# A change to a kernel

A Trainium2 kernel in raw Bass. Each change is traced through the code before it is run; then its result is given, and at the end why.

## The inputs

From the reference program:

~~~python
D_MODEL = 1024
BATCH = 1
SEQ = 1024
DEPTH = 2
N_MIXERS = 3
POOL_WINDOWS = (2, 4, 8, 16)
POOL_GROUPS = len(POOL_WINDOWS)
POOL_GROUP_DIM = D_MODEL // POOL_GROUPS
SGU_CHUNK = 128
SGU_WIDTH = D_MODEL
SGU_HEAD_DIM = 128
SGU_HEADS = SGU_WIDTH // SGU_HEAD_DIM
MLA_HEADS = 16
MLA_Q_LORA = 256
MLA_KV_LORA = 128
MLA_NOPE = 128
MLA_ROPE = 64
MLA_V = 128
ROPE_THETA = 10000.0
Q_BLOCK = 128
D_FF = 4 * D_MODEL
RMS_EPS = 1e-6
LN_EPS = 1e-5
MAX_POS_OFFSET = 4096
N_POOL_LAYERS = len(range(0, DEPTH, N_MIXERS))
N_SGU_LAYERS = len(range(1, DEPTH, N_MIXERS))
N_MLA_LAYERS = len(range(2, DEPTH, N_MIXERS))
DEPTH_2 = 1
GRID_W = 64
HEAD_DIM = 64
D_MIX = D_MODEL
A_HEADS = 8
A_KV_HEADS = 2
B_HEADS = 8
A_WIDTH = A_HEADS * HEAD_DIM
A_KV_WIDTH = A_KV_HEADS * HEAD_DIM
B_WIDTH = B_HEADS * HEAD_DIM
SPLITS = (A_WIDTH, A_KV_WIDTH, A_KV_WIDTH, A_WIDTH, B_WIDTH, B_WIDTH, B_WIDTH, B_WIDTH)
D_IN = sum(SPLITS)
AXIS_DIM = HEAD_DIM // 2
ROPE_PAIRS = AXIS_DIM // 2
def setup_inputs(seed=0):
    out = dict(first_inputs(seed))
    for name, value in second_inputs(seed + 1).items():
        if name != "x":
            out[name + "_2"] = value
    return out
def setup_inputs(seed=0):
    import zlib
    import numpy as np
    out = dict(_drawn_inputs(seed))
    spreads = {}
    factors = {'sgu_ln_g': 4.222,
     'sgu_ln_b': 8.0,
     'sgu_b_s': 2.808,
     'norm_gain_2': 8.0,
     'q_norm_a_2': 8.0,
     'k_norm_a_2': 8.0,
     'na_rpb_2': 35.89,
     'final_norm_gain_2': 7.776}
    for name, (base, spread) in spreads.items():
        noise = np.random.default_rng([zlib.crc32(name.encode()), seed]).standard_normal(out[name].shape)
        drawn = base * np.exp(spread * noise) if base else spread * noise
        out[name] = __import__('jax').numpy.asarray(drawn.astype(out[name].dtype))
    for name, factor in factors.items():
        out[name] = (out[name] * factor).astype(out[name].dtype)
    return out
~~~

## The kernel

This version passes the check below. Parts that the changes do not touch are left out, as marked.

~~~python
import concourse.bass as bass
import numpy as np
from concourse import mybir
F32 = mybir.dt.float32
F32R = mybir.dt.float32r
ALU = mybir.AluOpType
ACT = mybir.ActivationFunctionType
AX_X = mybir.AxisListType.X
P = 128
S = 1024
D = 1024
KT = D // P
NH = 2
H = S // NH
F = 4 * D
UC = 256
UNIT = KT * UC
CHUNKS = F // UC
FT = UC // P
MODS = 6 * KT
STAGES = 4
A_BANKS, D_BANKS = 2, 4
WINDOWS = (2, 4, 8, 16)
HD = 64
QT = S // P
GRID = 64
# ... lines 27 to 62 left out
    def add(self, **more):
        for name, k in more.items():
            self.n[name] += k
# ... lines 66 to 85 left out
def reach(eng, sem, count):
    if not isinstance(count, int) or count > 0:
        eng.wait_ge(sem, count)
def build(nc, x_in, cols_in, const_in, ada_w, pool_w, sgu_in, sgu_ws, sgu_bs, sgu_out, w1, w2,
          rope_in, mask_in, w_in2, rpb, w_out2, out):
    top = [(nc.sbuf_base + 31) // 32 * 32]
    def sb(name, shape, dt=F32, at=None):
        size = 4 * int(np.prod(shape[1:]))
        where = top[0] if at is None else at
        if at is None:
            top[0] += (size + 31) // 32 * 32
        assert where + size <= nc.sbuf_usable_end, name
        return nc.alloc_sbuf_tensor_at(name, shape, dt, offset=where)
    cols = sb("cols", [P, NCOLS])
    const = sb("const", [P, NCONST])
    ones = sb("ones", [P, P])
    epsc = sb("epsc", [P, 3])
    root = sb("root", [P, 1])
    c_act = sb("c_act", [P, KT])
    mod = sb("mod", [P, 2, MODS])
    gain = sb("gain", [P, 5, KT])
    pg = sb("pg", [P, KT])
    std = sb("std", [P, 4])
    std1 = sb("std1", [P, NH, 4])
# ... lines 110 to 113 left out
    X = sb("X", [P, KT, S])
    h_at = top[0]
    Hhi = sb("Hhi", [P, KT, S], F32R)
    Hlo = sb("Hlo", [P, KT, S], F32R)
    m_at = top[0]
    Mhi = sb("Mhi", [P, 2, FT, S], F32R)
    Mlo = sb("Mlo", [P, 2, FT, S], F32R)
    Whi = sb("Whi", [P, 2, UNIT], F32R)
    Wlo = sb("Wlo", [P, 2, UNIT], F32R)
    stage = sb("stage", [P, STAGES, UNIT])
    t_at = top[0]
# ... lines 125 to 129 left out
    acc_at = top[0] = t_at + 16 * S
    acc = sb("acc", [P, D])
    SUM2 = sb("SUM2", [P, H], at=m_at)
    Vhi = sb("Vhi", [P, 2, KT, P], F32R, at=t_at)
    Vlo = sb("Vlo", [P, 2, KT, P], F32R, at=t_at + 4 * 2 * S)
    ws = sb("ws", [P, KT, P], at=acc_at)
    bs = sb("bs", [P, KT, P])
    WShi = sb("WShi", [P, 2, P], F32R)
    WSlo = sb("WSlo", [P, 2, P], F32R)
    V = sb("V", [P, KT, D], at=m_at)
    bstat = sb("bstat", [P, KT, 2, 6], at=t_at)
# ... lines 141 to 159 stand in the diff
    QX = nc.dram_tensor("q_heads", (2, 16, HD, S), F32).ap()
    KX = nc.dram_tensor("k_heads", (2, 12, HD, S), F32).ap()
    VX = nc.dram_tensor("v_heads", (12, S, 2, HD), F32).ap()
    NF, NI = 14 * GRID, 9 * GRID
    BX = nc.dram_tensor("position_bias", (8, P, NF + NI), F32).ap()
    OH = sb("OH", [P, SLOTS, H], F32R, at=m_at)
    OL = sb("OL", [P, SLOTS, H], F32R, at=m_at + 4 * SLOTS * H)
    TA3 = sb("TA3", [P, 3, H], at=x_at + 20 * S)
    rope = sb("rope", [P, 2, S], at=acc_at)
# ... lines 169 to 183 left out
    PE_ = sb("probs", [P, 2, S], at=t_at)
# ... lines 185 to 193 left out
    PS_ALL = nc.alloc_psum_tensor("banks", [P, 8, H], F32)
    A, Dn, B6, B7 = PS_ALL[:, 0:2, :], PS_ALL[:, 2:6, :], PS_ALL[:, 6, :], PS_ALL[:, 7, :]
    SB_, TP, OB = PS_ALL[:, 0:4, :], PS_ALL[:, 4:6, :], PS_ALL[:, 6:8, :]
    def col(name):
        a, b = COLS[name]
        return cols[:, a:b]
    def con(name):
        a, b = CONST[name]
        return const[:, a:b]
    def half(hf):
        return slice(hf * H, (hf + 1) * H)
    def stats(hf):
        return (B6, A[:, 1, :])[hf]
    def pair_of(hf, v):
        return stats(hf)[:, 0:8].rearrange("p (t v) -> p v t", v=2)[:, v, :]
# ... lines 209 to 212 left out
    def adds(order, i):
        return sum(1 <= tile(order, n)[1] < KT - 1 for n in range(i + 1))
    def complete(order, hf):
# ... lines 216 to 225 stand in the diff
    cols_loaded, const_loaded = sem("cols_loaded"), sem("const_loaded")
    x_loaded = [sem(f"x_loaded{k}") for k in range(KT)]
    stage_in = [sem(f"stage_filled{i}") for i in range(STAGES)]
    unit_done = sem("unit_done")
    w_hi = sem("weight_hi")
    a_ready, a_free = sem("a_ready"), sem("a_free")
    d_ready, d_free = sem("d_ready"), sem("d_free")
    tb_ready = sem("tb_ready")
    ta_ready = sem("ta_ready")
    hi_done, lo_done = sem("hi_done"), sem("lo_done")
    sq_done, sum_done, stat_done = sem("square_done"), sem("sum_done"), sem("stat_done")
    g_sq_ready = sem("g_sq_ready")
    std_ready, both_ready, std1_ready = sem("std_ready"), sem("both_ready"), sem("std1_ready")
    x_rescaled = sem("x_rescaled")
    r1_own, r1_ready = sem("r1_own"), sem("r1_ready")
# ... lines 241 to 250 stand in the diff
    ws_loaded, ws_masked, bs_ready = sem("ws_loaded"), sem("ws_masked"), sem("bs_ready")
    x_stored, x_back, x_back_first = sem("x_stored"), sem("x_back"), sem("x_back_first")
    bs_own, row_sum = sem("bs_own"), sem("row_sum")
# ... lines 254 to 272 left out
    po_ready, out_done = sem("pooled_ready"), sem("out_done")
    def src_in(w, c):
        return w.rearrange("(k p) n -> p k n", p=P)[:, :, bass.ds(c * UC, UC)]
    def src_w2(l, c):
        return w2[l].rearrange("(q p) n -> p q n", p=P)[:, bass.ds(c * FT, FT), :]
    def src_ada(l, cc, q):
        return ada_w[l].rearrange("(k p) n -> p k n", p=P)[:, 2 * q:2 * q + 2, bass.ds(cc * D, D)]
# ... lines 280 to 297 left out
    def walk(eng, parts):
        do = {**dict.fromkeys(STEPS, nothing), **parts}
        T = Tally()
        def ada(l, cc, q):
            do["ada"](T, l, cc, q)
            T.add(u=1, ada=1)
        def mods(l, cc):
            do["mods"](T, l, cc)
            T.add(mod=1)
        def split(src, kind=None):
# ... lines 308 to 332 left out
        def count_norm(dual=False):
            T.add(q=2 * KT, s=0 if dual else 12, st=2 * KT if dual else 4, n=2)
        do["start"](T)
# ... lines 336 to 342 stand in the diff
                step("up", nxt, A4, par, first)
            def down(par, nxt, ahead=4):
                step("down", nxt, D16, mod[:, l, 5 * KT:6 * KT], par, ahead)
            def passes(first, count, with_ada):
                def body(i):
                    for half_pass in range(2):
                        c = 2 * (i + first) + half_pass
                        if with_ada:
                            ada(1, i, 2 * half_pass)
# ... lines 352 to 377 left out
        T.add(sp=1)
# ... lines 379 to 396 left out
        T.add(h=2 * KT)
# ... lines 398 to 405 left out
        T.add(sp=1)
        norm(4)
        ahead = [src_in(w_in2, c) for c in range(1, 13)] + [src_in(w_out2, c) for c in range(4)] + [LOADED] * 2
        for T.lead in range(2):
            do["ahead"](T, ahead[T.lead])
        T.lead = 2
# ... lines 412 to 416 left out
        T.add(c=-1)
        do["v_a"](T)
        T.add(a=2)
        do["vals"](T, 0, P, P)
        stores("vals", 0, P, P)
        T.add(c=1, d=8, o=8, ol=8)
# ... lines 423 to 443 left out
        T.add(h=2 * KT)
# ... lines 445 to 448 left out
        T.add(x=2 * KT)
# ... lines 450 to 452 left out
    def load_head(eng, T, kind, i, e, what, ahead=0):
# ... lines 454 to 470 left out
        if what == "q":
            src = QX[:, bass.ds(head, 1), :, :].rearrange("s h p n -> s (h p) n")
        else:
            src = KX["kh kl".split().index(what), bass.ds(kv, 1), :, :].broadcast_to([2, HD, S])
        for s in range(2):
            eng.dma_start(buffer[s * HD:(s + 1) * HD, e, :].bitcast(F32), src[s]).then_inc(qk_loaded[e], 16)
# ... lines 477 to 479 left out
    with block:
        @block.sync
        def _(sync):
            def load(T, src):
                if src is LOADED:
                    return
                s = (T.n["u"] + T.lead) % STAGES
                reach(sync, unit_done, T("u", 1 - STAGES + T.lead))
                sync.dma_start(stage[:, s, :].rearrange("p (a n) -> p a n", a=src.shape[1]),
                               src).then_inc(stage_in[s], 16)
            def start(T):
                sync.dma_start(cols[:], cols_in).then_inc(cols_loaded, 16)
            def opening(T):
                for k in range(KT):
# ... lines 494 to 506 stand in the diff
            def spill(T):
                if T("sp") == 1:
                    sync.wait_ge(x_back_first, 16 * FT)
                    sync.wait_ge(x_back, 16 * (KT - FT))
                for k in range(KT):
                    sync.wait_ge(d_free, T("d", KT + k + 1 - 16))
                    sync.dma_start(x_saved[k * P:(k + 1) * P, :], X[:, k, :]).then_inc(x_stored, 16)
            def spatial(T):
                sync.wait_ge(unit_done, T("u"))
                sync.wait_ge(mod_done, T("mod"))
# ... lines 517 to 519 left out
            def resplit(T):
                sync.wait_ge(x_stored, 16 * KT * T("sp"))
                for k in range(KT):
                    sync.wait_ge(lo_done, T("h", KT + k + 1))
                    sync.dma_start(X[:, k, :], x_saved[k * P:(k + 1) * P, :]).then_inc(x_back_first if k < FT else x_back, 16)
            def store(T, i, n_dma, lo, pairs):
# ... lines 526 to 528 left out
                for dst, src in pairs:
                    sync.dma_start(dst, src).then_inc(slot_stored[(T.n["o"] + i) % SLOTS], 16)
# ... lines 531 to 583 left out
            def position_bias(h):
                for par in range(2):
                    for row, n, at in ((1 - par, 14, 0), (3 - par, 9, NF)):
                        src = bass.AP(rpb.tensor, (h * 15 + row) * 127 + 63, [[127, n], [-1, GRID], [1, GRID]])
# ... lines 588 to 597 left out
            def finish(T):
                sync.wait_ge(d_free, T("d"))
                for hf in range(NH):
                    for k in range(KT):
                        reach(sync, x_scaled, T("x", KT * hf + k + 1 - 16))
                        sync.dma_start(out[k * P:(k + 1) * P, half(hf)], X[:, k, half(hf)]).then_inc(out_done, 16)
                sync.wait_ge(out_done, 16 * KT * NH)
# ... lines 605 to 609 left out
        def _(pool):
            def start(T):
                nc.gpsimd.memset(ones[:], 1.0).then_inc(set_ready, 1)
                nc.gpsimd.memset(epsc[:, 0:1], EPS).then_inc(set_ready, 1)
                nc.gpsimd.memset(epsc[:, 1:2], LN_EPS).then_inc(set_ready, 1)
                nc.gpsimd.memset(epsc[:, 2:3], EPS * EPS).then_inc(set_ready, 1)
                nc.gpsimd.memset(PH[:, :, 0:PAD], 0.0).then_inc(set_ready, 1)
                nc.gpsimd.memset(PS[:, :, 0:PAD], 0.0).then_inc(set_ready, 1)
                pool.wait_ge(set_ready, 6)
# ... lines 619 to 622 left out
            def add_squares(T, order, i):
# ... lines 624 to 627 left out
                pool.wait_ge(sq_done, T("q", i + 1))
# ... lines 629 to 635 left out
            def constant_term():
                pool.wait_ge(const_loaded, 16)
                pool.wait_ge(own_window, 4)
                nc.gpsimd.tensor_tensor(window[:], window[:], con("invc")[:, 15:64:16], ALU.mult).then_inc(own_window, 1)
                pool.wait_ge(own_window, 5)
                nc.gpsimd.tensor_tensor(window[:], window[:], ones[:, 0:4], ALU.subtract).then_inc(own_window, 1)
                pool.wait_ge(own_window, 6)
                pool.wait_ge(mod_done, 1)
                nc.gpsimd.tensor_tensor(shift[:].rearrange("p (g d) -> p g d", d=2),
# ... lines 645 to 693 stand in the diff
            def down(T, gate, par, ahead, then=None):
                if then not in (None, 4):
                    for i in range(2 * KT):
# ... lines 697 to 700 left out
            def heads(T, what, j, nf):
                if T.n["r"] == 0:
                    pool.wait_ge(lo_done, T("h"))
# ... lines 704 to 711 left out
            def spatial(T):
                pool.wait_ge(ws_loaded, 32)
                for h in range(KT):
                    nc.gpsimd.tensor_tensor(ws[:, h, :], ws[:, h, :], con("tri"), ALU.mult).then_inc(ws_masked, 1)
            def scale(T, u, kind):
                pool.wait_ge(rd_done, T("v", u + 1))
                pool.sem_inc(sums_seen, 1)
                row = PE_[:, u % 2, 0:width(kind, u)]
# ... lines 720 to 778 left out
        def _(act):
            def start(T):
                act.wait_ge(cols_loaded, 16)
                nc.scalar.activation(c_act[:], col("c"), ACT.Silu).then_inc(c_ready, 1)
            def split(T, src):
# ... lines 784 to 787 left out
                nc.scalar.activation(Whi[:, T.n["w"] % 2, :], stage[:, s, :], ACT.Copy).then_inc(w_hi, 1)
            def square(T, order, i, dual=False, flip=0):
# ... lines 790 to 801 left out
                nc.scalar.activation(SQ[:, i % 2, :], X[:, k ^ flip, half(hf)], ACT.Square).then_inc(sq_done, 1)
            def deviation(T, order, hf, dual=False):
                act.wait_ge(set_ready, 6)
                act.wait_ge(stat_done, T("st", complete(order, hf) if dual else 2 * hf + 2))
                reach(act, rstd_own, T("n", hf))
                if dual:
                    nc.scalar.activation(std1[:, hf, :], pair_of(hf, 0), ACT.Sqrt, scale=1.0 / D,
                                         bias=epsc[:, 0:1]).then_inc(std1_ready, 1)
                    act.wait_ge(both_ready, hf + 1)
                source = both[:] if dual else stats(hf)[:, 0:4]
                nc.scalar.activation(std[:], source, ACT.Sqrt, scale=1.0 / D,
                                     bias=epsc[:, 2:3] if dual else epsc[:, 0:1]).then_inc(std_ready, 1)
            def norm_hi(T, which, n):
                hf, k = n // KT, n % KT
                shift = 0.0 if which == 4 else mod[:, which // 2, (which % 2) * 3 * KT + k:(which % 2) * 3 * KT + k + 1]
                act.wait_ge(tb_ready, T("b", n + 1))
                nc.scalar.activation(Hhi[:, k, half(hf)], NB[:, n % 4, :], ACT.Identity, bias=shift).then_inc(hi_done, 1)
            def completed(T, order, i, at, then):
                act.wait_ge(d_free, at)
                square(T, order, i, then == 4, 6 if then == 1 else 0)
                if order == "down":
                    if i == 10:
                        deviation(T, order, 0, then == 4)
# ... lines 825 to 843 stand in the diff
                act.wait_ge(row_ready, cc + 1)
                act.wait_ge(unit_done, 4 * cc + 4)
                for h in range(2):
                    nc.scalar.activation((rows[0:1, cc, half(h)] if cc < 2 else row2[0:1, 0, half(h)]),
                                         row_bank(cc, h), ACT.Copy).then_inc(row_copied, 1)
# ... lines 849 to 874 stand in the diff
                squares_of(T, 2)
                squares_of(T, 3)
            def squares_of(T, j):
                for i in range(4 * j, 4 * j + 4):
                    completed(T, "project", i, i + 1, 1)
            def norm(T, which, order):
# ... lines 881 to 891 left out
            def project(T, j, gate, first, then=None):
                if j == 0 and then is not None:
                    act.wait_ge(set_ready, 6)
# ... lines 895 to 898 left out
            def up(T, par, first):
                for hf in range(NH):
                    for f in range(FT):
                        i = hf * FT + f
                        act.wait_ge(a_ready, T("a", i + 1))
                        if first and i == 0:
                            act.wait_ge(lo_done, T("h"))
                        reach(act, ta_ready, T("t", i - 1))
                        nc.scalar.activation(TB[:, i % 2, :], A[:, i % 2, :], ACT.Relu).then_inc(a_free, 1)
                        act.wait_ge(a_free, T("a", i + 1))
                        act.wait_ge(lo_done, T("h", i - 1))
                        nc.scalar.activation(TA[:, i % 2, :], TB[:, i % 2, :], ACT.Square).then_inc(ta_ready, 1)
                        act.wait_ge(ta_ready, T("t", i + 1))
                        nc.scalar.activation(Mhi[:, par, f, half(hf)], TA[:, i % 2, :], ACT.Copy).then_inc(hi_done, 1)
            def values(T, j):
                for i in range(KT):
                    act.wait_ge(a_ready, T("a", i + 1))
                    nc.scalar.activation(V[:, i, j * UC:(j + 1) * UC], A[:, i % 2, 0:UC], ACT.Gelu).then_inc(a_free, 1)
# ... lines 917 to 978 left out
            def plain(T, what, head):
                for i in range(4):
                    slot = slot_for(T, i)
                    act.wait_ge(d_ready, T("d", i + 1))
                    nc.scalar.activation(OH[:, slot, :], Dn[:, i, :], ACT.Copy,
                                         scale=HD ** -0.5 if what == "q" else 1.0).then_inc(out_hi, 1)
# ... lines 985 to 1007 left out
            def probs_hi(T, u, kind):
                for g, first, m in banks(width(kind, u)):
# ... lines 1010 to 1012 left out
                    nc.scalar.activation(probs_t(PTh, u, kind, first, m), TP[:, g, 0:m * P]
                                         .rearrange("p (k q) -> p k q", q=P), ACT.Copy).then_inc(th_done, 1)
            def lower_half(T, g):
                act.wait_ge(o_ready, T("vg", g + 1))
                reach(act, os_done, T("vg", g - 1))
                nc.scalar.activation(OT[0:HD, g % 2, :], OB[HD:P, g % 2, :], ACT.Copy).then_inc(ot_done, 1)
# ... lines 1019 to 1039 left out
        def _(dve):
# ... lines 1041 to 1043 left out
                instruction.then_inc(dve_own, 1)
                dve.wait_ge(dve_own, own[0])
            def start(T):
                dve.wait_ge(c_ready, 1)
# ... lines 1048 to 1054 stand in the diff
                if q == 0:
                    nc.vector.tensor_scalar(out=acc[:], in0=stage[:, s, 0:D], scalar1=c_act[:, 0:1], scalar2=None,
                                            op0=ALU.mult).then_inc(ada_half, 1)
                else:
                    nc.vector.scalar_tensor_tensor(out=acc[:], in0=stage[:, s, 0:D], scalar=c_act[:, 2 * q:2 * q + 1],
                                                   in1=acc[:], op0=ALU.mult, op1=ALU.add).then_inc(ada_half, 1)
                dve.wait_ge(ada_half, T("ada", 1))
                nc.vector.scalar_tensor_tensor(out=acc[:], in0=stage[:, s, D:2 * D],
                                               scalar=c_act[:, 2 * q + 1:2 * q + 2], in1=acc[:], op0=ALU.mult,
                                               op1=ALU.add).then_inc(unit_done, 1)
# ... lines 1065 to 1071 stand in the diff
                if first == 0:
                    dve.wait_ge(w_hi, T("w", 1 + w - T.n["w"]))
                at = slice(first * UNIT // 2, after * UNIT // 2)
                ins = nc.vector.tensor_tensor(Wlo[:, w % 2, at], stage[:, u % STAGES, at],
                                              Whi[:, w % 2, at].bitcast(F32), ALU.subtract)
                if after == 2:
                    ins.then_inc(unit_done, 1)
            def make_gain(T, which):
                if which == 4:
# ... lines 1081 to 1084 left out
                    nc.vector.tensor_tensor(gain[:, 4, :], col("final_g"), col("gain2"), ALU.mult).then_inc(gain_ready, 1)
                    return
                l, sc = which // 2, (which % 2) * 3 * KT + KT
                dve.wait_ge(mod_done, T("mod"))
# ... lines 1089 to 1091 left out
            def invert(T, hf, dual=False):
# ... lines 1093 to 1102 left out
                dve.wait_ge(std_ready, T("n", hf + 1))
                reach(dve, rstd_ready, T("n", hf))
                nc.vector.reciprocal(rstd[:], std[:]).then_inc(rstd_own, 1)
            def opening(T):
# ... lines 1107 to 1122 stand in the diff
                dve.wait_ge(set_ready, 6)
                dve.wait_ge(tb_ready, 2 * n + 2)
                for j in range(group + 1):
                    chained(nc.vector.tensor_tensor(PS[:, j % 2, PAD:], last[:, PAD:],
                                                    last[:, PAD - reach_back:PAD + S - reach_back], ALU.add))
                    last, reach_back = PS[:, j % 2, :], 2 * reach_back
                chained(nc.vector.scalar_tensor_tensor(out=PO[:, k, :], in0=last[:, PAD:],
                                                       scalar=1.0 / WINDOWS[group], in1=PH[:, n % 2, PAD:],
                                                       op0=ALU.mult, op1=ALU.subtract))
                chained(nc.vector.tensor_tensor(PF[:], last[:, PAD:PAD + 16],
                                                con("invc")[:, group * 16:(group + 1) * 16], ALU.mult))
                nc.vector.tensor_tensor(PO[:, k, 0:16], PF[:], PH[:, n % 2, PAD:PAD + 16],
                                        ALU.subtract).then_inc(po_ready, 1)
            def first_mods(count, *columns):
# ... lines 1137 to 1168 stand in the diff
                    dve.wait_ge(d_ready, i + 1)
                    nc.vector.scalar_tensor_tensor(out=X[:, k, half(hf)], in0=Dn[:, i % D_BANKS, :],
                                                   scalar=pg[:, k:k + 1], in1=X[:, k, half(hf)],
                                                   op0=ALU.mult, op1=ALU.add).then_inc(d_free, 1)
            def split_lo(T, i, out_lo, out_hi):
                dve.wait_ge(hi_done, T("h", i + 1))
                nc.vector.tensor_tensor(out_lo, TA[:, i % 2, :], out_hi.bitcast(F32),
                                        ALU.subtract).then_inc(lo_done, 1)
            def norm_scaled(T, which, n):
# ... lines 1178 to 1182 left out
                nc.vector.scalar_tensor_tensor(out=NB[:, n % 4, :], in0=X[:, k, half(hf)],
                                               scalar=gain[:, which, k:k + 1], in1=(B7, Dn[:, 0, :])[hf],
                                               op0=ALU.mult, op1=ALU.mult).then_inc(tb_ready, 1)
            def norm_lo(T, which, n):
                hf, k = n // KT, n % KT
                shift = 0.0 if which == 4 else mod[:, which // 2, (which % 2) * 3 * KT + k:(which % 2) * 3 * KT + k + 1]
                dve.wait_ge(hi_done, T("h", n + 1))
                nc.vector.scalar_tensor_tensor(out=Hlo[:, k, half(hf)], in0=NB[:, n % 4, :], scalar=shift,
                                               in1=Hhi[:, k, half(hf)].bitcast(F32), op0=ALU.add,
                                               op1=ALU.subtract).then_inc(lo_done, 1)
# ... lines 1193 to 1233 left out
            def spatial(T):
                dve.wait_ge(ws_loaded, 32)
                dve.wait_ge(row_sum, 1)
                for h in range(KT):
                    bank = (B6, B7)[h // 4]
# ... lines 1239 to 1264 left out
            def mix(T, j):
                for h in range(2):
                    head = 2 * j + h
                    for hf in range(NH):
# ... lines 1269 to 1272 left out
                        bank = Dn[:, i % D_BANKS, :]
# ... lines 1274 to 1374 left out
            def row_maxima(T, u, kind, n):
# ... lines 1376 to 1379 left out
                else:
# ... lines 1381 to 1387 left out
                    bank = SB_[:, 2 * (u % 2):2 * (u % 2) + 2, :].rearrange("p b n -> p (b n)")[:, 0:n]
# ... lines 1389 to 1451 left out
        def _(pe):
            def product(out_bank, hi_lo_w, hi_lo_x, start, stop):
                (whi, wlo), (xhi, xlo) = hi_lo_w, hi_lo_x
                nc.tensor.matmul(out_bank, whi, xhi, start=start, stop=False)
                nc.tensor.matmul(out_bank, whi, xlo, start=False, stop=False)
                return nc.tensor.matmul(out_bank, wlo, xhi, start=False, stop=stop)
            def weights(T, at):
                c = T.n["c"] % 2
                return Whi[:, c, at:at + P], Wlo[:, c, at:at + P]
            def start(T):
                pe.wait_ge(set_ready, 6)
            def ada(T, l, cc, q):
                pass
# ... lines 1465 to 1471 stand in the diff
                ins.then_inc(ada_sum, 1)
            def stat(T, hf, squares, start, stop, weights=None):
                rhs = ones[:, 0:1] if weights is None else weights
                n = rhs.shape[-1]
                for t in range(4):
                    ins = nc.tensor.matmul(stats(hf)[:, n * t:n * t + n], squares[:, t * P:(t + 1) * P], rhs,
# ... lines 1478 to 1482 left out
            def eighth(T, order, hf):
                i = complete(order, hf) - 1
                pe.wait_ge(sq_done, T("q", i + 1))
                stat(T, hf, SQ[:, i % 2, :], False, True)
            def both_stats(T, i):
                hf, k = tile("down", i)
                pe.wait_ge(sq_done, T("q", i + 1))
                pe.wait_ge(g_sq_ready, 2)
                stat(T, hf, SQ[:, i % 2, :], k == 0, k == KT - 1, g_sq[:, k, :])
            def spread(T, hf, bank):
                pe.wait_ge(rstd_own, T("n", hf + 1))
                if T.n["n"] == 0:
                    pe.wait_ge(const_loaded, 16)
                along_columns(bank).then_inc(rstd_ready, 1)
# ... lines 1497 to 1514 left out
            def ada_rows(u):
                cc, q = u // 4, u % 4
                if u == 0:
                    pe.wait_ge(c_ready, 1)
                if u == 8:
                    pe.wait_ge(x_std, 2)
                pe.wait_ge(stage_in[u % STAGES], 16 * (u // STAGES + 1))
                for k in range(2):
                    for h in range(2):
                        ins = nc.tensor.matmul(row_bank(cc, h), c_act[:, 2 * q + k:2 * q + k + 1],
                                               stage[:, u % STAGES, k * D + h * H:k * D + (h + 1) * H],
                                               start=q + k == 0, stop=q + k == 4)
                        if q == 3 and k == 1 and h == 0:
# ... lines 1528 to 1554 stand in the diff
                    both_stats(T, 15)
                else:
                    first_seven(T, order, 1)
                    eighth(T, order, 1)
                if order == "project":
                    pe.wait_ge(tb_ready, T("b"))
                    spread(T, 0, B7)
                spread(T, 1, Dn[:, 0, :])
            def pool_group(T, j):
                g = 3 - j
                for i in range(4):
# ... lines 1566 to 1594 stand in the diff
                    for f in range(FT):
                        i = hf * FT + f
                        reach(pe, a_free, T("a", i - A_BANKS + 1))
                        for k in range(KT):
                            if first and f == 0:
                                pe.wait_ge(lo_done, T("h", hf * KT + k + 1 - 2 * KT))
                            ins = product(A[:, i % A_BANKS, :], weights(T, k * UC + f * P),
                                          (Hhi[:, k, half(hf)], Hlo[:, k, half(hf)]), k == 0, k == KT - 1)
                        ins.then_inc(a_ready, 1)
            def down(T, gate, par, ahead, then=None):
                pe.wait_ge(unit_done, T("uc"))
                for hf in range(NH):
                    for k in range(KT):
                        i = hf * KT + k
                        reach(pe, d_free, T("d", i - D_BANKS + 1))
                        for f in range(FT):
                            if i == 0:
                                pe.wait_ge(lo_done, T("h", -ahead))
# ... lines 1613 to 1617 left out
            def spatial(T):
                pe.wait_ge(ws_masked, KT)
                pe.wait_ge(tb_ready, T("b"))
# ... lines 1621 to 1623 left out
            def values(T, j):
                pe.wait_ge(unit_done, T("uc"))
                c = T.n["c"] % 2
                for i in range(KT):
                    reach(pe, a_free, T("a", i - A_BANKS + 1))
                    for k in range(KT):
                        if j == 0:
                            pe.wait_ge(lo_done, T("h", KT * (i // 4) + k + 1 - 2 * KT))
# ... lines 1632 to 1713 left out
                        ins = nc.tensor.matmul(B6[:, t * P:(t + 1) * P], HX[:, t, :], con("ident"),
                                               start=True, stop=True)
# ... lines 1716 to 1730 left out
            def vals(T, head, at, n):
                pe.wait_ge(unit_done, T("uc"))
                c = T.n["c"] % 2
                for i in range(QT):
# ... lines 1735 to 1742 left out
                    tok, bank = slice(i * P, (i + 1) * P), Dn[:, i % D_BANKS, 0:n]
# ... lines 1744 to 1749 left out
            def scores(T, u, kind, n, before):
# ... lines 1751 to 1758 left out
                for at in range(0, n, H):
                    m = min(H, n - at)
                    bank = SB_[:, 2 * (u % 2) + at // H, 0:m]
# ... lines 1762 to 1772 left out
                        ins = nc.tensor.transpose(TP[:, g, k * P:(k + 1) * P], PE_[:, u % 2, a:a + P], con("ident"))
# ... lines 1774 to 1813 left out
def constants():
    ident = np.eye(P, dtype=np.float32)
# ... lines 1816 to 1826 left out
def rope_tables():
    t = np.arange(S)
    inv = np.float32(10000.0) ** (-np.arange(16, dtype=np.float32) * np.float32(2.0 / 32))
    row = (t // GRID).astype(np.float32)[:, None] * inv
# ... lines 1831 to 1876 left out
~~~

## The check

Each version is built for the chip and then run in the instruction-level simulator with its race detector on. The run must end, and the outputs must be finite and agree with the reference within bounds. A version can fail by a data race, a semaphore race, a deadlock, NaN or inf, wrong values, a read of memory that it has not written, or a refusal by the build. The simulator fills memory that was never written with NaN and refuses most reads of bytes that still belong to an earlier tile.

## Change 1, to the kernel above

~~~diff
--- before.py
+++ after.py
@@ -141,19 +141,16 @@
     mv = sb("mv", [P, KT, 2])
     vstd = sb("vstd", [P, KT])
     vrs = sb("vrs", [P, KT])
-    PW = sb("PW", [P, UNIT], at=acc_at)
+    PW = sb("PW", [P, UNIT], at=m_at + 32 * S)
     PO = sb("PO", [P, KT, S], at=h_at + 4 * KT * S)
-    XSQ = sb("XSQ", [P, 2, S], at=t_at)
+    XSQ = sb("XSQ", [P, 4, S], at=t_at)
     PAD = 16
     PH = sb("PH", [P, 2, PAD + S], at=m_at + 4 * H)
     PS = sb("PS", [P, 2, PAD + S], at=m_at + 4 * H + 8 * (PAD + S))
-    PG = sb("PG", [P, 2, S], at=m_at + 4 * H + 16 * (PAD + S))
+    PG = sb("PG", [P, KT, S], at=h_at)
     PF = sb("PF", [P, 16], at=m_at + 4 * H + 24 * (PAD + S) )
-    RS = sb("RS", [P, 2, H], at=m_at + 27200)
-    C3 = sb("C3", [P, KT, D], at=h_at)
     w_at = m_at + 32 * S
     rows = sb("rows", [1, 2, D], at=w_at + 4 * UNIT)
-    acc3 = sb("acc3", [P, D], at=w_at + 12 * UNIT)
     row2 = sb("row2", [1, 1, D], at=w_at + 12 * UNIT + 4 * D)
     window = sb("window", [P, 4])
     shift = sb("shift", [P, KT])
@@ -216,10 +213,10 @@
         return KT * (hf + 1) if order == "down" else 14 + 2 * hf
     def pooled_tile(n):
         return KT - 2 - n // 2 * 2 + n % 2
-    def pool_columns(cc):
-        return A[:, cc == 2, cc * KT:cc * KT + KT]
+    def mod_columns(cc):
+        return Dn[:, 0, cc * KT:cc * KT + KT] if cc < 2 else A[:, 0, cc * KT:cc * KT + KT]
     def row_bank(cc, h):
-        return PS_ALL[0:1, (2 + 2 * cc if cc < 2 else 6) + h, :]
+        return PS_ALL[0:1, (2, 4, 0)[cc] + h, :]
     def half_of(r):
         return r % 4 // 2 if r < 8 else r - 8
     sem = nc.alloc_semaphore
@@ -241,10 +238,10 @@
     rstd_own, rstd_ready = sem("rstd_own"), sem("rstd_ready")
     x_sum, x_std, x_rstd = sem("x_sum"), sem("x_std"), sem("x_rstd")
     row_ready, row_copied = sem("row_ready"), sem("row_copied")
-    c3_loaded, c3_scaled, c3_added = sem("c3_loaded"), sem("c3_scaled"), sem("c3_added")
+    x_paired, x_spread = sem("x_paired"), sem("x_spread")
     own_window, shift_ready = sem("own_window"), sem("shift_ready")
-    pooled_g, po_tail = sem("pooled_scaled"), sem("pooled_tail")
-    pool_w_loaded, pool_w_split = sem("pool_w_loaded"), sem("pool_w_split")
+    pooled_g = sem("pooled_scaled")
+    pool_w_loaded = sem("pool_w_loaded")
     ada_half, ada_sum, mod_done = sem("ada_half"), sem("ada_sum"), sem("mod_done")
     dve_own, c_ready, set_ready = sem("dve_own"), sem("c_ready"), sem("set_ready")
     gain_ready = sem("gain_ready")
@@ -336,7 +333,7 @@
         do["opening"](T)
         T.add(q=KT)
         do["pool"](T)
-        T.add(u=17, ada=4, mod=3, w=2, c=1, b=16, h=KT, g=1, d=16)
+        T.add(u=21, ada=8, mod=4, w=2, c=1, b=16, g=1, d=16)
         T.n["un"] = T.n["u"]
         def mlp(l, ada_passes):
             def up(par, nxt, first=False):
@@ -494,13 +491,10 @@
                     sync.dma_start(X[:, k, :], x_in[k * P:(k + 1) * P, :]).then_inc(x_loaded[k], 16)
                 sync.dma_start(const[:], const_in).then_inc(const_loaded, 16)
             def pool(T):
-                for u in range(17):
-                    if u == 4:
-                        for q in range(4):
-                            sync.dma_start(C3[:, 2 * q:2 * q + 2, :], src_ada(0, 3, q)).then_inc(c3_loaded, 16)
+                for u in range(21):
                     if u == 8:
                         sync.dma_start(PW[:].rearrange("p (a n) -> p a n", a=KT), src_pool).then_inc(pool_w_loaded, 16)
-                    src = src_in(w1[0], 0) if u == 12 else src_ada(0, u // 4 if u < 12 else 4, (u - u // 13) % 4)
+                    src = src_in(w1[0], 0) if u == 12 else src_ada(0, (u - u // 13) // 4, (u - u // 13) % 4)
                     reach(sync, unit_done, u + 1 - STAGES)
                     sync.dma_start(stage[:, u % STAGES, :].rearrange("p (a n) -> p a n", a=src.shape[1]),
                                    src).then_inc(stage_in[u % STAGES], 16)
@@ -645,49 +639,15 @@
                                         mod[:, 0, 0:KT].rearrange("p (g d) -> p g d", d=2),
                                         window[:].rearrange("p (g d) -> p g d", d=1).broadcast_to([P, 4, 2]),
                                         ALU.mult).then_inc(shift_ready, 1)
-            def pool_weights_lo():
-                pool.wait_ge(pool_w_loaded, 16)
-                pool.wait_ge(w_hi, 1)
-                nc.gpsimd.tensor_tensor(Wlo[:, 0, :], PW[:], Whi[:, 0, :].bitcast(F32),
-                                        ALU.subtract).then_inc(pool_w_split, 1)
-            def first_weights_lo():
-                pool.wait_ge(unit_done, 12)
-                pool.wait_ge(w_hi, 2)
-                nc.gpsimd.tensor_tensor(Wlo[:, 1, :], stage[:, 12 % STAGES, :], Whi[:, 1, :].bitcast(F32),
-                                        ALU.subtract).then_inc(unit_done, 1)
-            def pooled_lo(n):
-                k = pooled_tile(n)
-                pool.wait_ge(hi_done, n + 1)
-                nc.gpsimd.tensor_tensor(Hlo[:, k, :], PG[:, n % 2, :], Hhi[:, k, :].bitcast(F32),
-                                        ALU.subtract).then_inc(lo_done, 1)
-            def pool_pairs(n):
-                k = pooled_tile(n)
-                x = PH[:, n % 2]
-                pool.wait_ge(tb_ready, 2 * n + 2)
-                nc.gpsimd.tensor_tensor(PO[:, k, 1:S], x[:, PAD:PAD + S - 1], x[:, PAD + 1:PAD + S],
-                                        ALU.subtract).then_inc(po_tail, 1)
-                nc.gpsimd.tensor_tensor(PO[:, k, 0:1], x[:, PAD:PAD + 1], x[:, PAD:PAD + 1],
-                                        ALU.subtract).then_inc(po_ready, 1)
             def opening(T):
-                for k in range(1, KT):
-                    pool.wait_ge(c3_scaled, k + 1)
-                    reach(pool, c3_added, k - 1)
-                    nc.gpsimd.tensor_tensor(acc3[:], C3[:, 0, :] if k == 1 else acc3[:], C3[:, k, :],
-                                            ALU.add).then_inc(c3_added, 1)
+                for m in range(4):
+                    pool.wait_ge(sq_done, 2 * m + 2)
+                    at = 2 * m % 4
+                    nc.gpsimd.tensor_tensor(XSQ[:, at, :], XSQ[:, at, :], XSQ[:, at + 1, :], ALU.add).then_inc(x_paired, 1)
             def pool_step(T):
                 constant_term()
-                pool_weights_lo()
-                for n in range(6):
-                    pooled_lo(n)
-                pool_pairs(6)
-                squares_of(T, 0)
-                pool_pairs(7)
-                pooled_lo(6)
-                squares_of(T, 1)
-                pooled_lo(7)
-                first_weights_lo()
-                squares_of(T, 2)
-                squares_of(T, 3)
+                for j in range(4):
+                    squares_of(T, j)
             def squares_of(T, j):
                 for i in range(4 * j, 4 * j + 4):
                     add_squares(T, "project", i)
@@ -825,19 +785,17 @@
                     if i >= 14:
                         norm_hi(T, then, i - 14)
             def opening(T):
+                act.wait_ge(set_ready, 6)
+                nc.scalar.activation(root[:], epsc[:, 0:1], ACT.Sqrt)
                 for k in range(KT):
                     act.wait_ge(x_loaded[k], 16)
-                    reach(act, x_sum, 2 * k - 2)
-                    nc.scalar.activation(XSQ[:, k % 2, :], X[:, k, :], ACT.Square).then_inc(sq_done, 1)
-                act.wait_ge(set_ready, 6)
+                    if k >= 4:
+                        act.wait_ge(x_sum, 2 * (k // 2) - 2)
+                    nc.scalar.activation(XSQ[:, k % 4, :], X[:, k, :], ACT.Square).then_inc(sq_done, 1)
                 for hf in range(NH):
-                    act.wait_ge(x_sum, 2 * KT - 1 + hf)
-                    nc.scalar.activation(RS[:, hf, :], (B7, B6)[hf], ACT.Sqrt, scale=1.0 / D,
+                    act.wait_ge(x_sum, 7 + hf)
+                    nc.scalar.activation(std1[:, hf, :], stats(hf)[:, 0:4], ACT.Sqrt, scale=1.0 / D,
                                          bias=epsc[:, 0:1]).then_inc(x_std, 1)
-                act.wait_ge(c3_loaded, 16 * 4)
-                for k in range(KT):
-                    nc.scalar.activation(C3[:, k, :], C3[:, k, :], ACT.Copy,
-                                         scale=c_act[:, k:k + 1]).then_inc(c3_scaled, 1)
                 copy_row(0)
                 copy_row(1)
             def copy_row(cc):
@@ -849,26 +807,18 @@
             def scaled(n):
                 k = pooled_tile(n)
                 act.wait_ge(po_ready, n + 1)
-                reach(act, po_tail, n - 5)
-                reach(act, lo_done, n - 1)
-                nc.scalar.activation(PG[:, n % 2, :], PO[:, k, :], ACT.Identity, scale=gain[:, 0, k:k + 1],
+                nc.scalar.activation(PG[:, k, :], PO[:, k, :], ACT.Identity, scale=gain[:, 0, k:k + 1],
                                      bias=shift[:, k:k + 1]).then_inc(pooled_g, 1)
-                act.wait_ge(pooled_g, n + 1)
-                nc.scalar.activation(Hhi[:, k, :], PG[:, n % 2, :], ACT.Copy).then_inc(hi_done, 1)
             def pool(T):
-                act.wait_ge(pool_w_loaded, 16)
-                nc.scalar.activation(Whi[:, 0, :], PW[:], ACT.Copy).then_inc(w_hi, 1)
                 act.wait_ge(gain_ready, 1)
                 act.wait_ge(shift_ready, 1)
-                act.wait_ge(c3_added, KT - 1)
-                for n in range(6):
-                    if n == 4:
-                        copy_row(2)
+                for n in range(5):
+                    scaled(n)
+                copy_row(2)
+                for n in range(5, KT):
                     scaled(n)
                 squares_of(T, 0)
-                scaled(6)
                 squares_of(T, 1)
-                scaled(7)
                 act.wait_ge(stage_in[12 % STAGES], 16 * (12 // STAGES + 1))
                 act.wait_ge(mod_done, 2)
                 nc.scalar.activation(Whi[:, 1, :], stage[:, 12 % STAGES, :], ACT.Copy).then_inc(w_hi, 1)
@@ -1048,7 +998,6 @@
             def ada(T, l, cc, q):
                 s = T.n["u"] % STAGES
                 if q == 0:
-                    dve.wait_ge(pool_w_split, 1)
                     reach(dve, ada_sum, T("mod"))
                 dve.wait_ge(stage_in[s], T.fill() * 16)
                 reach(dve, unit_done, T("u"))
@@ -1065,7 +1014,7 @@
             def mods(T, l, cc):
                 dve.wait_ge(ada_sum, T("mod", 1))
                 b = COLS[f"ada_b{l}"][0]
-                sums_of = pool_columns(4) if T.n["mod"] == 2 else B6[:, 0:KT]
+                sums_of = mod_columns(cc) if T.n["mod"] in (2, 3) else B6[:, 0:KT]
                 nc.vector.tensor_tensor(mod[:, l, bass.ds(cc * KT, KT)], sums_of,
                                         cols[:, bass.ds(cc * KT + b, KT)], ALU.add).then_inc(mod_done, 1)
             def weights_lo(T, u, w, first, after):
@@ -1107,16 +1056,22 @@
                 dve.wait_ge(const_loaded, 16)
                 for hf in range(NH):
                     dve.wait_ge(x_std, hf + 1)
-                    nc.vector.reciprocal(RS[:, hf, :], RS[:, hf, :]).then_inc(x_rstd, 1)
+                    nc.vector.reciprocal(std1[:, hf, :], std1[:, hf, :]).then_inc(x_rstd, 1)
             def normed(n):
                 k = pooled_tile(n)
-                for hf in range(NH):
-                    dve.wait_ge(x_rstd, hf + 1)
+                for hf, bank in enumerate((B7, B6)):
+                    dve.wait_ge(x_spread, hf + 1)
                     if n >= 2:
                         reach(dve, po_ready, n - 1)
                     nc.vector.scalar_tensor_tensor(out=PH[:, n % 2, PAD + hf * H:PAD + (hf + 1) * H],
-                                                   in0=X[:, k, half(hf)], scalar=0.5 if k < 2 else 1.0, in1=RS[:, hf, :],
+                                                   in0=X[:, k, half(hf)], scalar=0.5 if k < 2 else 1.0, in1=bank,
                                                    op0=ALU.mult, op1=ALU.mult).then_inc(tb_ready, 1)
+            def pooled_pair(n):
+                k, x = pooled_tile(n), PH[:, n % 2]
+                dve.wait_ge(tb_ready, 2 * n + 2)
+                nc.vector.tensor_tensor(PO[:, k, 1:S], x[:, PAD:PAD + S - 1], x[:, PAD + 1:PAD + S], ALU.subtract)
+                nc.vector.tensor_tensor(PO[:, k, 0:1], x[:, PAD:PAD + 1], x[:, PAD:PAD + 1],
+                                        ALU.subtract).then_inc(po_ready, 1)
             def pooled(n):
                 k = pooled_tile(n)
                 group, last, reach_back = k // 2, PH[:, n % 2, :], 1
@@ -1137,32 +1092,41 @@
                 dve.wait_ge(ada_sum, count)
                 for cc in columns:
                     at = slice(cc * KT, (cc + 1) * KT)
-                    ins = nc.vector.tensor_tensor(mod[:, 0, at], pool_columns(cc), col("ada_b0")[:, at], ALU.add)
+                    ins = nc.vector.tensor_tensor(mod[:, 0, at], mod_columns(cc), col("ada_b0")[:, at], ALU.add)
                 ins.then_inc(mod_done, 1)
             def pool(T):
                 for n in range(6):
                     normed(n)
                     pooled(n)
                     if n == 2:
-                        first_mods(1, 0, 1, 3)
+                        first_mods(1, 0, 1)
                         T.add(mod=1)
                         make_gain(T, 0)
                         T.add(mod=-1)
-                normed(6)
-                normed(7)
+                for n in (6, 7):
+                    normed(n)
+                    pooled_pair(n)
                 first_mods(2, 2)
                 dve.wait_ge(mod_done, 2)
                 chained(nc.vector.tensor_tensor(pg[:], mod[:, 0, 2 * KT:3 * KT], col("pool_scale"), ALU.mult))
-                for j in range(3):
-                    add_pooled(j)
+                add_pooled(0)
+                dve.wait_ge(unit_done, 12)
+                dve.wait_ge(w_hi, 1)
+                nc.vector.tensor_tensor(Wlo[:, 1, :], stage[:, 12 % STAGES, :], Whi[:, 1, :].bitcast(F32),
+                                        ALU.subtract).then_inc(unit_done, 1)
+                add_pooled(1)
                 T.add(u=13, mod=2)
-                for q in range(4):
-                    ada(T, 0, 4, q)
-                    T.add(u=1, ada=1)
-                    if q == 1:
-                        add_pooled(3)
-                mods(T, 0, 4)
-                T.add(u=-17, ada=-4, mod=-2)
+                for cc in (3, 4):
+                    for q in range(4):
+                        ada(T, 0, cc, q)
+                        T.add(u=1, ada=1)
+                        if cc == 4 and q == 1:
+                            add_pooled(3)
+                    mods(T, 0, cc)
+                    T.add(mod=1)
+                    if cc == 3:
+                        add_pooled(2)
+                T.add(u=-21, ada=-8, mod=-4)
             def add_pooled(j):
                 for i in range(4 * j, 4 * j + 4):
                     hf, k = i % 4 // 2, KT - 2 - 2 * j + i % 2
@@ -1465,7 +1429,7 @@
             def mods(T, l, cc):
                 pe.wait_ge(unit_done, T("u"))
                 reach(pe, mod_done, T("mod"))
-                sums_of = pool_columns(4) if T.n["mod"] == 2 else B6[:, 0:KT]
+                sums_of = mod_columns(cc) if T.n["mod"] in (2, 3) else B6[:, 0:KT]
                 for j in range(KT):
                     ins = nc.tensor.matmul(sums_of[:, j:j + 1], acc[:, j * P:(j + 1) * P], ones[:, 0:1],
                                            start=True, stop=True)
@@ -1528,27 +1492,33 @@
                             ins.then_inc(row_ready, 1)
                 ins.then_inc(unit_done, 1)
             def turn_rows(cc):
-                pe.wait_ge(row_copied, 2 * cc + 2)
+                pe.wait_ge(row_copied, 4 if cc < 2 else 6)
                 row = rows[0:1, cc] if cc < 2 else row2[0:1, 0]
                 for j in range(KT):
-                    ins = nc.tensor.matmul(pool_columns(cc)[:, j:j + 1], row[:, j * P:(j + 1) * P], ones[0:1, 0:1],
+                    ins = nc.tensor.matmul(mod_columns(cc)[:, j:j + 1], row[:, j * P:(j + 1) * P], ones[0:1, 0:1],
                                            start=True, stop=True)
                 return ins
             def opening(T):
-                for k in range(KT):
-                    pe.wait_ge(sq_done, k + 1)
+                for m in range(4):
+                    pe.wait_ge(x_paired, m + 1)
                     for hf in range(NH):
-                        nc.tensor.matmul((B7, B6)[hf], ones[:], XSQ[:, k % 2, half(hf)], start=k == 0,
-                                         stop=k == KT - 1).then_inc(x_sum, 1)
-                for u in range(9):
+                        for t in range(4):
+                            at = hf * H + t * P
+                            ins = nc.tensor.matmul(stats(hf)[:, t:t + 1], XSQ[:, 2 * m % 4, at:at + P], ones[:, 0:1],
+                                                   start=m == t == 0, stop=m == t == 3)
+                        ins.then_inc(x_sum, 1)
+                ada_rows(0)
+                pe.wait_ge(const_loaded, 16)
+                for hf, bank in enumerate((B7, B6)):
+                    pe.wait_ge(x_rstd, hf + 1)
+                    for t in range(4):
+                        ins = nc.tensor.matmul(bank[:, t * P:(t + 1) * P], std1[:, hf, t:t + 1].broadcast_to([P, P]),
+                                               con("ident"), start=True, stop=True)
+                    ins.then_inc(x_spread, 1)
+                for u in range(1, 9):
                     ada_rows(u)
                 turn_rows(0)
-                turn_rows(1)
-                pe.wait_ge(c3_added, KT - 1)
-                for j in range(KT):
-                    ins = nc.tensor.matmul(pool_columns(3)[:, j:j + 1], acc3[:, j * P:(j + 1) * P], ones[:, 0:1],
-                                           start=True, stop=True)
-                ins.then_inc(ada_sum, 1)
+                turn_rows(1).then_inc(ada_sum, 1)
             def norm(T, which, order):
                 if which == 4:
                     both_stats(T, 14)
@@ -1566,29 +1536,33 @@
                     hf, d, n = i // 2, i % 2, 4 * j + i
                     reach(pe, d_free, n - D_BANKS + 1)
                     for kk in range(2):
-                        pe.wait_ge(lo_done, 2 * j + kk + 1)
-                        ins = product(Dn[:, i, :], weights(T, (2 * g + kk) * 2 * P + d * P),
-                                      (Hhi[:, 2 * g + kk, half(hf)], Hlo[:, 2 * g + kk, half(hf)]),
-                                      kk == 0, kk == 1)
+                        pe.wait_ge(pooled_g, 2 * j + kk + 1)
+                        w = (2 * g + kk) * 2 * P + d * P
+                        ins = nc.tensor.matmul(Dn[:, i, :], PW[:, w:w + P], PG[:, 2 * g + kk, half(hf)],
+                                               start=kk == 0, stop=kk == 1)
                     ins.then_inc(d_ready, 1)
                     if n == 14:
-                        pe.wait_ge(mod_done, 2)
+                        pe.wait_ge(tb_ready, 2 * KT)
                         first_seven(T, "project", 0)
                     if n == 15:
                         eighth(T, "project", 0)
             def pool(T):
                 ada_rows(9)
-                pe.wait_ge(pool_w_split, 1)
-                pe.wait_ge(row_copied, 4)
+                pe.wait_ge(pool_w_loaded, 16)
+                pe.wait_ge(mod_done, 1)
                 pool_group(T, 0)
                 ada_rows(10)
                 ada_rows(11)
                 turn_rows(2).then_inc(ada_sum, 1)
-                for j in range(1, 4):
-                    pool_group(T, j)
+                pool_group(T, 1)
+                pool_group(T, 2)
                 T.add(u=17, mod=2)
+                mods(T, 0, 3)
+                T.add(u=-17, mod=-2)
+                pool_group(T, 3)
+                T.add(u=21, mod=3)
                 mods(T, 0, 4)
-                T.add(u=-17, mod=-2)
+                T.add(u=-21, mod=-3)
             def up(T, par, first=False):
                 pe.wait_ge(unit_done, T("uc"))
                 for hf in range(NH):
~~~

### Trace

1. The diff in order.
 - Allocations: `PW` moves to `m_at + 32 * S`, `XSQ` has 4 slots at `t_at`, `PG` has 8 slots at `h_at`; `RS`, `C3`, `acc3` go.
 - `pool_columns` becomes `mod_columns` (Dn bank 0 for cc 0 and 1, A bank 0 otherwise); `row_bank(2, h)` is banks 0, 1.
 - Semaphores: `x_paired`, `x_spread` added; `c3_*`, `po_tail`, `pool_w_split` removed.
 - Walk: `T.add(u=21, ada=8, mod=4, w=2, c=1, b=16, g=1, d=16)`; h is dropped, w stays 2.
 - Sync: 21 units, no C3 loads.
 - GpSimd: adds square pairs; both weight-lo splits, `pooled_lo` and `pool_pairs` go.
 - ScalarE: root preload, 4-slot squares, small `std1` Sqrt, `scaled` without a high part, only `Whi[:, 1]` written.
 - VectorE: `pooled_pair`, the `Wlo[:, 1]` subtraction, ada for cc 3 and 4.
 - TensorE: column stats, spreads, plain fp32 pool matmuls, two `mods`.

2. Space and aliases. `XSQ` takes 4*1024*4 = 16384 bytes = 16S and ends exactly at `acc_at = t_at + 16 * S`. `PG` takes 32S, the size of `Hhi`, and `PO` starts at `h_at + 32S`. Mhi plus Mlo are 32S, so `PW` (8192 bytes) is exactly Whi slot 0, and `rows` is slot 1. `row2` is the upper half of Wlo slot 1. No overlap is live at this stage.

3. Do squares overwrite a slot still in use? For k=4 and 5 the wait is `x_sum` 2, for k=6 and 7 it is 4. Pair m=0 raises `x_sum` to 2 after TensorE has read slot 0, and that matmul waited on `x_paired` 1, so GpSimd is done with slot 1 too. Pair m=1 covers slots 2 and 3 by the same chain. GpSimd's m=2 addition waits `sq_done` 6. These are ordered.

4. Stats banks. hf=0 goes to B6, hf=1 to A bank 1, columns 0:4. `start=m == t == 0` clears bits once per bank; columns 1 to 3 at m=0 find clear bits and overwrite, as the Trainium skill's PSUM page describes for several groups in one bank. `x_sum` reaches 8; ScalarE waits 7, then 8. At 7 hf=0 is finished, and TensorE is writing the other bank.

5. Spread. `std1` broadcast as stationary against `ident` gives out[m, n] = std1[n]. B7 waits `x_rstd` 1, and B6 waits 2, which follows ScalarE's read of B6. `normed` waits `x_spread` 1, then 2. TensorE next writes B6 at n=14, after `tb_ready` 16, which all `normed` reads have passed.

6. Row banks. cc 0 uses banks 2, 3 and cc 1 banks 4, 5; `turn_rows` waits `row_copied` 4 before writing bank 2. u=8 waits `x_std` 2 before bank 1 is written. `pool_group(0)` waits `mod_done` 1, so VectorE has read bank 2. `turn_rows(2)` writes bank 0 after `row_copied` 6. All hold.

7. `pooled_pair`: the large subtraction carries no increment, the one-element one raises `po_ready`. Could ScalarE read early? The Trainium skill says of the VectorE queue that it is strict FIFO, and its DRAIN note says the next op does not start until the pipe empties, unless that op is not held. `first_mods` likewise increments only on its last op, for a GpSimd reader waiting on `mod_done`. The two writes are disjoint. For token 0 the value is x - x = 0, and tiles 0 and 1 are scaled by 0.5, so the numbers are right.

8. Front part of the pool phase. ScalarE runs `scaled(0..4)`, needing `po_ready` 5. VectorE produces that with only `ada_sum` 1 for n=2. TensorE finishes `pool_group(0)` from `pooled_g` 2, then rows 10 and 11. `copy_row(2)` then has `unit_done` 12, and `turn_rows(2)` raises `ada_sum` to 2. `scaled(5..7)` need only VectorE. `first_mods(2, 2)` raises `mod_done` to 2. No cycle so far.

9. VectorE next runs `add_pooled(0)`, i=0..3, which brings `d_free` to 4. Then come
 `dve.wait_ge(unit_done, 12)` and `dve.wait_ge(w_hi, 1)`, and only afterwards `add_pooled(1)`. Who raises `w_hi` to 1? GpSimd does not, and the `Whi[:, 0]` copy that once gave the first increment is removed. The only one left here is the `Whi[:, 1]` copy in ScalarE's `pool`.

10. What stands before that copy on ScalarE? After `scaled(7)` come `squares_of(T, 0)` and `squares_of(T, 1)`, both context lines. `squares_of(T, 1)` calls `completed(T, "project", i, i + 1, 1)` for i=4..7, whose first line is `act.wait_ge(d_free, at)`. For i=4 that is `d_free` >= 5.

11. Who gives the fifth `d_free`? `add_pooled(1)` at i=4, on VectorE, behind `w_hi` >= 1. ScalarE holds `w_hi` behind `d_free` 5, and VectorE holds `d_free` 5 behind `w_hi` 1. Both queues are in order, and no other engine raises either semaphore. In the kernel before, the second split was GpSimd's `first_weights_lo`, waiting `w_hi` 2, so VectorE went on through `add_pooled(1)` and `(2)` unhindered. The cycle closes on every schedule.

12. Do other counts agree? `ada_sum` 3 and 4 match `T("mod", 1)` at mod 2 and 3; u=17 and u=21 match `mods` on TensorE; h=0 matches the removed `hi_done` and `lo_done` increments. For w, the phase now raises `w_hi` once while the walk adds 2. `weights_lo` waits `T("w", 1 + w - T.n["w"])`, which on a plain tally runs one ahead of the increments. The Tally body is left out, so this is secondary; it too points to a wait never met.

13. Weighing: memory, bank and PSUM accesses in the opening close. The first fault is the cycle of steps 9 to 11, independent of timing and of hidden lines. The forecast is that the kernel stalls in the pool phase, with ScalarE waiting for `d_free` 5 and VectorE for `w_hi` 1, and TensorE and GpSimd stuck behind them.

Verdict before the run: it deadlocks (chance of passing: 3 in 100).

### Result

The version deadlocked.

~~~text
DeadlockException: Deadlock detected!
simulate(): machine quiescent with 10 timeline(s) still parked — deadlock:
  Core 0: DVE waits for ACT, ACT waits for DVE.
  The program has branches, so an instruction said to be still to come may never run.
  Core 0: DVE is stuck at I-4768 (TensorTensor, kernel.py:1115): weight_hi (Sem115) is 0 and must be >= 1. ACT I-2076 (Activation, kernel.py:824) would add 1, but comes 9 instructions after I-2063, where ACT is stuck; 48 more instructions would add to it.
  Core 0: ACT is stuck at I-2063 (EventSemaphore, just before kernel.py:762): d_free (Sem119) is 4 and must be >= 5. DVE I-4770 (TensorScalarPtr, kernel.py:1134) would add 1, but comes 1 instruction after I-4768, where DVE is stuck; 259 more instructions would add to it.
  Core 0: SP is stuck at I-171 (DMACopy, kernel.py:499): unit_done (Sem114) is 12 and must be >= 13. DVE I-4768 (TensorTensor, kernel.py:1115) would add 1, but DVE is stuck at it; 64 more instructions would add to it.
  Core 0: PL is stuck at I-1180 (EventSemaphore, just before kernel.py:629): square_done (Sem124) is 12 and must be >= 13. ACT I-2064 (Activation, kernel.py:762) would add 1, but comes 1 instruction after I-2063, where 
~~~

## Trying a fix

Steps 9 to 11 found this cycle: I-4768 holds DVE at `weight_hi` 0 of 1, I-2063 holds ACT at `d_free` 4 of 5. The copy must precede `squares_of(T, 1)`. Step 12's slip needs mending too: two `w_hi` increments for `w=2`. The message is cut after I-2063.

~~~diff
--- before.py
+++ after.py
@@ -819,8 +819,9 @@
                     scaled(n)
                 squares_of(T, 0)
-                squares_of(T, 1)
                 act.wait_ge(stage_in[12 % STAGES], 16 * (12 // STAGES + 1))
                 act.wait_ge(mod_done, 2)
-                nc.scalar.activation(Whi[:, 1, :], stage[:, 12 % STAGES, :], ACT.Copy).then_inc(w_hi, 1)
+                for at in (slice(0, UNIT // 2), slice(UNIT // 2, UNIT)):
+                    nc.scalar.activation(Whi[:, 1, at], stage[:, 12 % STAGES, at], ACT.Copy).then_inc(w_hi, 1)
+                squares_of(T, 1)
                 squares_of(T, 2)
                 squares_of(T, 3)
@@ -1112,5 +1113,5 @@
                 add_pooled(0)
                 dve.wait_ge(unit_done, 12)
-                dve.wait_ge(w_hi, 1)
+                dve.wait_ge(w_hi, 2)
                 nc.vector.tensor_tensor(Wlo[:, 1, :], stage[:, 12 % STAGES, :], Whi[:, 1, :].bitcast(F32),
                                         ALU.subtract).then_inc(unit_done, 1)
~~~

`squares_of(T, 0)` needs only `d_free` 4, which `add_pooled(0)` gives, and `mod_done` 2 comes earlier, so both half copies run and VectorE reaches `add_pooled(1)`. Two increments match `w=2` and keep slot parity, so `weights_lo` should find its count. The chief risk is a later fault hidden by the stall, such as a race or wrong values where lines are left out. Chance of passing: 80 in 100.

The patched version passed the check.

The run confirms that the patch as a whole cures the fault; the patched version was not run on a chip. It gives up one whole copy for two halves, and `squares_of(T, 1)` now follows them. "The copy must precede" is too strong: the subtraction could instead stand after `add_pooled(1)`. "Needs only `d_free` 4" counts that semaphore alone. The second increment guesses at the left-out Tally, and no run tests it alone.

## Why change 1 failed

The deciding rule comes from the code: each engine issues its stream in order, so two waits whose increments each stand behind the other's wait can never be met. Before the change, GpSimd carried the wait for the second split, outside the VectorE queue that frees the banks. The Trainium skill's page on debugging hangs names an unsatisfiable set of semaphore waits as a cause of hangs, so a chip would hang too (not run).

The trace in hindsight. Steps 9 to 11 decided it, and they hold.

Step 7 leans on the DRAIN note and omits the warning in the same section that DRAIN is not a data-visibility fence. Its appeal to the DRAIN note is therefore weaker than written, but the strict FIFO queue, with `po_ready` on the later op, carries the closure; the patched version, which keeps those lines, passed in the simulator only.

Step 12 rested on the left-out Tally body. The `w_hi` shortfall, one increment against `w=2`, stands in the printed lines. That a later wait is never met is likely, but no run shows it: the deadlock came first, and the patched version makes two increments.

Step 13's GpSimd is confirmed parked; the printed part of the message does not reach TensorE.

To carry over. When work moves from one engine to another, write the receiving engine's queue beside that of the engine that raises the semaphore of each moved wait, and check that the wait is met by an increment that does not itself sit behind work after that wait. Also recount the semaphore's increments against the walk's tally when a producer is removed.
